# A change to a kernel

A Trainium2 kernel in raw Bass. Each change is traced through the code before it is run; then its result is given, and at the end why.

## The inputs

From the reference program:

~~~python
D_MODEL = 1024
BATCH = 1
SEQ = 256
DEPTH = 1
CHUNK = 64
Q_BLOCK = 128
EPS = 1e-6
FOX_HEADS = 4
FOX_DIM = 128
GDN_HEADS = 4
GDN_DK = 128
GDN_DV = 128
GDN_CONV = 4
SB_HEADS = 4
SB_DIM = 128
MEM_TOKENS = 256
MEM_HEADS = 4
MEM_DIM = 128
D_FF = 2816
FFN_CONV = 3
N_BRANCH = 3
FOX_W = FOX_HEADS * FOX_DIM
GDN_KW = GDN_HEADS * GDN_DK
GDN_VW = GDN_HEADS * GDN_DV
SB_W = SB_HEADS * SB_DIM
MEM_W = MEM_HEADS * MEM_DIM
IN_SPLITS = (
    FOX_W, FOX_W, FOX_W, FOX_HEADS,
    GDN_KW, GDN_KW, GDN_VW, GDN_HEADS, GDN_HEADS, GDN_VW,
    SB_W, SB_W, SB_W,
    N_BRANCH * D_MODEL,
)
N_IN = sum(IN_SPLITS)
D_MIX = D_MODEL
N_ATTN_HEADS = 8
ATTN_HEAD_DIM = 64
D_ATTN = N_ATTN_HEADS * ATTN_HEAD_DIM
D_POOL = D_MIX - D_ATTN
POOL_WINDOWS = (2, 4, 8, 16)
N_POOL_GROUPS = len(POOL_WINDOWS)
POOL_GROUP_DIM = D_POOL // N_POOL_GROUPS
D_IN = 3 * D_ATTN + D_POOL
MOBA_BLOCK = 256
MOBA_TOPK = 3
Q_CHUNK = 32
N_MEM = 256
XA_HEADS = 4
XA_HEAD_DIM = D_MODEL // XA_HEADS
def setup_inputs(seed=0):
    out = dict(first_inputs(seed))
    for name, value in second_inputs(seed + 1).items():
        if name != "x":
            out[name + "_2"] = value
    return out
def setup_inputs(seed=0):
    import zlib
    import numpy as np
    out = dict(_drawn_inputs(seed))
    spreads = {}
    factors = {'norm_mix': 3.277,
     'fox_qnorm': 8.0,
     'fox_knorm': 8.0,
     'gdn_onorm': 6.936,
     'gate_bias': 8.0,
     'norm_xq': 8.0,
     'norm_mem': 8.0,
     'mq_norm': 8.0,
     'mk_norm': 8.0,
     'norm_ffn': 12.602,
     'ffn_conv_b': 24.774,
     'ffn1_pre_g_2': 64.0,
     'ffn1_post_g_2': 64.0,
     'mix_pre_g_2': 48.081,
     'pool_scale_2': 56.432,
     'mix_post_g_2': 54.945,
     'xa_pre_g_2': 8.0,
     'mem_g_2': 6.633,
     'xa_post_g_2': 63.22,
     'ffn2_pre_g_2': 64.0,
     'ffn2_post_g_2': 64.0}
    for name, (base, spread) in spreads.items():
        noise = np.random.default_rng([zlib.crc32(name.encode()), seed]).standard_normal(out[name].shape)
        drawn = base * np.exp(spread * noise) if base else spread * noise
        out[name] = __import__('jax').numpy.asarray(drawn.astype(out[name].dtype))
    for name, factor in factors.items():
        out[name] = (out[name] * factor).astype(out[name].dtype)
    return out
~~~

## The kernel

This version passes the check below. Parts that the changes do not touch are left out, as marked.

~~~python
from contextlib import ExitStack
import numpy as np
import concourse.bass as bass
from concourse import mybir
F32 = mybir.dt.float32
F32R = mybir.dt.float32r
ALU = mybir.AluOpType
ACT = mybir.ActivationFunctionType
AX_X = mybir.AxisListType.X
P = 128
T = 256
NT = T // P
D = 1024
KD = D // P
HD = 128
NH = 4
DFF = 2816
KF = DFF // P
EPS = 1e-6
NEG = -1e30
CH = 64
RING = 3
LEAD = 2
# ... lines 24 to 32 left out
def param_columns():
    col, n = {}, 0
    for name, rows in [("norm_mix", 8), ("norm_xq", 8), ("norm_mem", 8), ("norm_ffn", 8), ("ffn1_pre_g_2", 8),
                       ("mix_pre_g_2", 8), ("xa_pre_g_2", 8), ("mem_g_2", 8), ("ffn2_pre_g_2", 8),
                       ("gdn_conv", 48), ("fox_qnorm", 1), ("fox_knorm", 1), ("gdn_onorm", 1),
                       ("mq_norm", 1), ("mk_norm", 1)]:
        col[name] = n
        n += rows
    first = n
    n = 128
    for name, rows in [("ffn_conv", 3 * 2 * KF), ("ffn_conv_b", 2 * KF), ("gate_bias", 24), ("pool_scale_2", 4)]:
        col[name] = n
        n += rows
    return col, first, n
class Plan:
# ... lines 48 to 54 stand in the diff
        self.number[(name, *args)] = self.count[engine]
        self.engine[name] = engine
    def take(self, user, banks, reader):
        self.bank_wait[user] = [r for r in dict.fromkeys(self.bank_read.get(b) for b in banks) if r]
        for b in banks:
            self.bank_read[b] = reader
def build_chunks(w):
    out = []
    def kpn(a):
        return a.rearrange("(k p) n -> p k n", p=P)
    def cols(name, c0, x, banks, evac, **k):
        out.append(dict(kind="A", srcs=[((0, 256), kpn(w[name][:, c0:c0 + 256]))], x=x, banks=banks, evac=evac, **k))
    turn = [0]
    def two_banks():
        turn[0] += 1
# ... lines 70 to 84 stand in the diff
    out.append(dict(kind="S", srcs=[((0, 8), kpn(w[win][:, GB:GB + 8])), ((8, 12), kpn(w[win][:, FF:FF + 4])),
                                    ((12, P), kpn(w[win][:, GZ:GZ + P - 12]))], x="x", banks=(2,), evac="rows"))
    for what, c0 in (("fq", FQ), ("fk", FK)):
# ... lines 88 to 90 left out
    for what, c0 in (("sq", SQ), ("sk", SK)):
# ... lines 92 to 96 left out
    for i in range(12):
        wide(win, GATES + 256 * i, "x", "add", to="gate", i=i)
    for br in BRANCHES:
        name = ("w_oa", "w_ob", "w_oc")[br]
# ... lines 101 to 121 stand in the diff
                b = 2 * (left % 4)
# ... lines 123 to 148 stand in the diff
def build_plan(chunks):
    pl = Plan()
    pl.chunks = chunks
# ... lines 152 to 158 stand in the diff
            for link_ in links:
                if i < len(link_):
                    place(link_[i])
        side[:] = [chain for chain in side if chain]
    def place(s):
        if callable(s):
            s()
        else:
            pl.add(*s)
    def drain():
        while side:
            hook()
    def split(c):
# ... lines 172 to 178 stand in the diff
        elif ch["x"] in ("x", "m1", "m2"):
# ... lines 180 to 188 stand in the diff
        if ch["kind"] in "AWOS":
            if "f" in ch:
                reader = ("cd", ch["i"]) if ch["f"] == 0 else ("ua" if ch["part"] == "up" else "ga", ch["f"], ch["i"])
            else:
                reader = end[ev]
# ... lines 194 to 210 stand in the diff
            pl.add("dve", "rows0")
        elif ev == "conv":
# ... lines 213 to 219 left out
        elif ev == "gate":
            pl.add("dve", "ga", ch["f"], ch["i"])
            late.append(("act", "fs", ch["f"], ch["i"]))
# ... lines 223 to 237 stand in the diff
                pl.add("act", "ca", i)
                pl.add("dve", "cd", i)
            rest = [("dve", "fm", f, i), ("act", "fh", f, i), ("dve", "fl", f, i)]
            if f == 0:
                late.extend([("act", "fs", f, i)] + rest)
            else:
# ... lines 244 to 261 stand in the diff
        ready[into] = ("nl", name)
    def hn(*jobs):
        links = [[("act", "hn_sq", jobs[0])]]
        for n, job in enumerate(jobs):
# ... lines 266 to 282 left out
    def attend(kind, h):
        lane = kind, h
        return [[("pe", "sc", *lane), ("dve", "sm", *lane), ("act", "ex", *lane), ("dve", "pn", *lane)],
                [("pe", "pt", *lane), ("act", "pc", *lane)],
                [("pe", "pv", *lane), ("act", "oc", *lane)] + ([] if kind == "fox" else [("dve", "ol", *lane)])]
# ... lines 288 to 291 left out
    pl.add("pool", "consts")
    pl.add("pe", "params")
# ... lines 294 to 300 stand in the diff
    for _ in range(7):
        mm(c)
# ... lines 303 to 313 left out
    for _ in range(4):
# ... lines 315 to 323 left out
    if not any(chain is b for chain in side):
        side.append(b)
    for _ in range(6):
# ... lines 327 to 330 left out
    if not any(chain is b for chain in side):
        side.append(b)
    for _ in range(2):
# ... lines 334 to 336 left out
    for _ in range(12):
# ... lines 338 to 341 left out
    drain()
    for nth, br in enumerate(BRANCHES):
# ... lines 344 to 364 left out
    ready["x"] = ("mixl",)
    pl.add("pool", "mem_load")
    mm(c)
# ... lines 368 to 381 stand in the diff
        mm(c)
        c += 1
    drain()
    side.append(hn("mq0", "mq1"))
    mm(c)
    norm_scale("mem_g_2")
# ... lines 388 to 463 stand in the diff
    assert c == n, (c, n)
    return pl
def two_blocks_kernel(nc, w, out):
    chunks = build_chunks(w)
    plan = build_plan(chunks)
    COL, n_first, n_cols = param_columns()
    with ExitStack() as fixed:
        def sb(name, shape, dt=F32, stack=fixed):
            return stack.enter_context(nc.sbuf_tensor(name, shape, dt))
# ... lines 473 to 478 left out
        ident = sb("ident", [P, P])
        ones = sb("ones", [P, P])
        cmask = sb("cmask", [P, NT, T])
        pcol = sb("pcol", [P, 3 * P])
        small = sb("small", [P, 64])
        eps = small[:, 0:1]
        ms = small[:, 32:34]
        rn = small[:, 34:36]
# ... lines 487 to 533 left out
        xs = sb("xs", [P, NT, D], stack=r2p)
        gain = sb("gain", [P, D], stack=r2p)
# ... lines 536 to 558 left out
        pin = sb("pin", [P, 4, T], stack=r5)
# ... lines 560 to 562 left out
        y5h = sb("y5h", [P, KD, T], F32R, stack=r5)
        y5l = sb("y5l", [P, KD, T], F32R, stack=r5)
        S5 = [sb(f"S5{i}", [P, 512], stack=r5) for i in range(2)]
        PT5 = [sb(f"PT5{i}", [P, 512], stack=r5) for i in range(2)]
        poolw = sb("poolw", [P, 4, P], stack=r5)
        win = sb("win", [P, 2, T], stack=r5)
# ... lines 569 to 574 stand in the diff
        def sem(name):
            return fixed.enter_context(nc.semaphore(name))
        pe_done, act_done, dve_done, pool_done = (sem(s) for s in ("pe_done", "act_done", "dve_done", "pool_done"))
        DONE = {"pe": pe_done, "act": act_done, "dve": dve_done, "pool": pool_done}
# ... lines 579 to 582 left out
        def at(name, *args):
            return plan.number[(name, *args)]
        landed, used = [], [0] * RING
        for c, ch in enumerate(chunks):
# ... lines 587 to 589 left out
        last = {ch["name"]: c for c, ch in enumerate(chunks) if ch["kind"] == "R"}
# ... lines 591 to 593 left out
        LAST_NORM = {last["ffn1_w_down_2"]: "ffn1_pre_g_2", last["w_out_2"]: "mix_pre_g_2", last["xa_wo_2"]: "xa_pre_g_2",
# ... lines 595 to 618 left out
        prow = gates[:, 0:3, 0:P]
        lev_tmp = [gates[:, 15, i * P:(i + 1) * P] for i in range(2)]
        xs1 = gates[:, 16:24, :].rearrange("p a b -> p (a b)").rearrange("p (t d) -> p t d", t=NT)
        BOTH = {"x": xhl, "m1": mhl, "m2": m2hl}
        XHL = {"x": (xh, xl), "m1": (mh, ml), "m2": (m2h, m2l), "ym": (y2h, y2l), "y5": (y5h, y5l),
# ... lines 624 to 626 left out
        NORM = {"norm_mix": (x, xh, xl), "norm_xq": (x, xh, xl), "norm_ffn": (x, xh, xl), "norm_mem": (memx, mh, ml),
# ... lines 628 to 631 left out
        def pcolumn(name, i=0):
            return pcol[:, COL[name] + i:COL[name] + i + 1]
        HN = {}
# ... lines 635 to 648 left out
        def lane(kind, h):
# ... lines 650 to 666 left out
        def _(sp):
# ... lines 668 to 683 left out
        def _(pool):
            linked = [0]
            def link(ins):
                linked[0] += 1
                ins.then_inc(pool_link, 1)
                pool.wait_ge(pool_link, linked[0])
            def select(outp, inp, pattern, base, cm, fill, op=ALU.is_ge):
                return pool.affine_select(out=outp, in_=inp, pattern=pattern, compare_op=op, fill=fill,
                                          base=base, channel_multiplier=cm)
# ... lines 693 to 731 left out
            def l_mask(t, l):
# ... lines 733 to 739 left out
                pool.tensor_tensor(gMs[l % 2][:, :, :], gM[:, :, :], lev[:, l, :].unsqueeze(1).to_broadcast([P, NH, P]),
                                   ALU.mult).then_inc(pool_done, 1)
            def mem_load():
                pool.wait_ge(dve_done, at("mixl", 3))
                pool.dma_start(memx[:, :, :], w["mem"].rearrange("(t p) d -> p t d", p=P)).then_inc(mem_in, 16)
                pool.memset(small[:, 60:61], 0.0).then_inc(pool_done, 1)
            def gain_load(i):
                if i:
                    pool.wait_ge(dve_done, at("post2", POSTS[i - 1], 1))
                else:
                    pool.wait_ge(dve_done, at("nl", "norm_ffn", 3))
                name = ("ffn1_post_g_2", "mix_post_g_2", "xa_post_g_2", "ffn2_post_g_2")[i]
                pool.dma_start(gain[:, :], w[name].to_broadcast([P, D])).then_inc(gains_in, 16)
                pool.memset(small[:, 61:62], 0.0).then_inc(pool_done, 1)
            def mem2_load():
                pool.wait_ge(dve_done, at("nd", "norm_mem", 1))
                pool.dma_start(memx[:, :, :], w["mem_2"].rearrange("(t p) d -> p t d", p=P)).then_inc(mem2_in, 16)
                pool.memset(small[:, 62:63], 0.0).then_inc(pool_done, 1)
            def pool_tables():
                pool.wait_ge(dve_done, at("nl", "mix_pre_g_2", 3))
                pool.dma_start(poolw[:, :, :], w["pool_w_2"].rearrange("(g c) d -> c g d", c=P)).then_inc(pw_in, 16)
# ... lines 761 to 769 left out
        def _(pe):
            def params():
# ... lines 772 to 778 stand in the diff
                slot, (Xh, Xl), b = c % RING, XHL[ch["x"]], ch["banks"]
                if part == 0:
# ... lines 781 to 787 stand in the diff
                if ch["kind"] in "SA":
                    if ch["kind"] == "S":
# ... lines 790 to 794 left out
                    for k in ks:
                        if k % 2 == 0 and part == 0 and c in plan.fresh and plan.fresh[c]:
                            pe.wait_ge(dve_done, at(*plan.fresh[c], k // 2))
# ... lines 798 to 808 stand in the diff
                                        skip_group_check=True)
                elif ch["kind"] == "O":
# ... lines 811 to 816 left out
                elif ch["kind"] == "V":
                    for kk in range(2 * part, 2 * part + 2):
                        k = 4 * ch["half"] + kk
                        if k % 2 == 0 and c in plan.fresh and plan.fresh[c]:
                            pe.wait_ge(dve_done, at(*plan.fresh[c], k // 2))
                        for t in range(NT):
                            for i, (v, a) in enumerate(((Xh, wh), (Xh, wl), (Xl, wh))):
# ... lines 824 to 837 stand in the diff
                pe.wait_ge(dve_done, at("nd", name, 1))
                for step in plan.bank_wait[("nt", name, j)]:
                    pe.wait_ge(DONE[plan.engine[step[0]]], at(*step))
# ... lines 841 to 847 stand in the diff
                for i in range(3):
                    ins = pe.matmul(bank(4 + i // 2)[0:4, (i % 2) * T:(i % 2 + 1) * T], ident[0:12, 4 * i:4 * i + 4], R12,
# ... lines 850 to 859 left out
            def hn_sum(job):
                dst, sq, rr, b, *_ = HN[job]
# ... lines 862 to 867 stand in the diff
                    pe.wait_ge(dve_done, at("hn_mul", HN_BEFORE[job]))
                pe.matmul(bank(b), ones[:, :], flat(sq[:]), start=True, stop=True).then_inc(pe_done, 1)
# ... lines 870 to 999 left out
            def pv(kind, h):
                s_, pt_, b, *_ = lane(kind, h)
                pe.wait_ge(act_done, at("pc", kind, h))
                if kind in ("mem", "xa", "moba", "fox"):
                    pe.wait_ge(act_done, at("copy", chunk_of({"mem": "mv", "xa": "xv1", "moba": "bv", "fox": "fv"}[kind], None)))
# ... lines 1005 to 1030 left out
                pe.matmul(bank(6)[:, 0:T], sv_[:, 0, h * HD:(h + 1) * HD], S1[:, 0:T], start=True, stop=False)
                pe.matmul(bank(6)[:, P:T], sv_[:, 1, h * HD:(h + 1) * HD], S1[:, T:T + P], start=False, stop=True).then_inc(pe_done, 1)
            def pl_mm(g):
# ... lines 1034 to 1042 stand in the diff
            linked = [0]
            def link(ins):
                linked[0] += 1
                ins.then_inc(act_link, 1)
                act.wait_ge(act_link, linked[0])
            nc.scalar.preload_act_table_set(LOG_EXP)
            def tables(phase):
                ins = nc.scalar.preload_act_table_set(LOG_EXP)
                act.activation(small[:, 59:60], eps, ACT.Copy).then_inc(act_done, 1)
            def hi(c):
# ... lines 1053 to 1055 left out
                act.activation(whi[c % RING][:, :], raw[c % RING][:, :], ACT.Copy).then_inc(act_done, 1)
            def ns(name, t):
                src, junk = NORM[name][0], (xs1 if name == "norm_mix" else xs)
# ... lines 1059 to 1064 left out
                if name in ("norm_xq", "norm_ffn", "ffn1_pre_g_2"):
                    act.wait_ge(dve_done, at("resid", LAST_ROWS[name], t))
                elif name in LAST_ROWS:
                    act.wait_ge(dve_done, at("post2", LAST_ROWS[name], t))
# ... lines 1069 to 1085 stand in the diff
                act.activation(ealog, alog, ACT.Exp)
                act.activation(EBR, GBR, ACT.Exp, scale=-1.0)
                link(act.activation(E2, W2, ACT.Abs))
                link(act.activation(E2, E2, ACT.Exp, scale=-1.0))
                act.activation(E2, E2, ACT.Ln, bias=1.0).then_inc(act_done, 1)
            def rows4():
                act.wait_ge(dve_done, at("rows3"))
                act.activation(EGC, gc[:, :], ACT.Exp)
                act.activation(ETAIL, TAIL, ACT.Exp).then_inc(act_done, 1)
            def cv_mul(c):
# ... lines 1096 to 1098 left out
                for m in range(2):
                    ins = act.activation(dst[:, 2 * (i % 2) + m, :], bank(chunks[c]["banks"][0])[:, m * T:(m + 1) * T], ACT.Copy,
                                         scale=pcolumn("gdn_conv", 3 * 12 + 2 * i + m))
# ... lines 1102 to 1113 left out
            def gzs():
# ... lines 1115 to 1117 left out
                act.activation(small[:, 59:60], eps, ACT.Copy).then_inc(act_done, 1)
            def gsig(br):
                g = gates[:, 8 * br:8 * br + 8, :]
                act.wait_ge(dve_done, at("add", chunk_of("gate", 11)))
# ... lines 1122 to 1129 left out
            def hn_r(job):
                dst, sq, rr, b, g, inv, f, gate = HN[job]
# ... lines 1132 to 1160 left out
            def ex(kind, h):
# ... lines 1162 to 1166 left out
                src = s_ if kind in ("fox", "moba") else bank(b)
                for t in range(NT):
                    ins = act.activation(s_[:, t * T:(t + 1) * T], src[:, t * T:(t + 1) * T], ACT.Exp, bias=nm[:, t:t + 1],
                                         scale=f, accum_out=rs[:, t:t + 1])
# ... lines 1171 to 1205 left out
            def z_oc(h):
                act.wait_ge(pe_done, at("z_o", h))
                act.activation(sq_[:, h, :], bank(6)[:, 0:T], ACT.Copy).then_inc(act_done, 1)
            def yh(br):
# ... lines 1210 to 1213 left out
                act.activation(ybh[br][:, :, :], (fq_, gq_, sq_)[br][:, :, :], ACT.Copy).then_inc(act_done, 1)
            def mixh(q):
                act.wait_ge(dve_done, at("mix", q))
                act.activation(xh[:, 2 * q:2 * q + 2, :], gates[:, 2 * q:2 * q + 2, :], ACT.Copy).then_inc(act_done, 1)
# ... lines 1218 to 1238 left out
                ins.then_inc(act_done, 1)
            def fh(f, i):
# ... lines 1241 to 1258 stand in the diff
            linked = [0]
            def link(ins):
                linked[0] += 1
                ins.then_inc(dve_link, 1)
                dve.wait_ge(dve_link, linked[0])
            def lo(c):
                dve.wait_ge(act_done, at("hi", c))
# ... lines 1266 to 1284 stand in the diff
                dve.tensor_copy(R12, bank(chunks[chunk_of("rows", None)]["banks"][0])[0:12, 0:T]).then_inc(dve_done, 1)
            def rows1():
# ... lines 1287 to 1290 left out
                dve.tensor_scalar(W2[:, 0, :], bank(5)[0:4, 0:T], fbias, -1.0, ALU.add, ALU.mult).then_inc(dve_done, 1)
            def rows3():
# ... lines 1293 to 1307 left out
                dve.tensor_tensor(TAIL.rearrange("h (j c) -> h j c", c=CH), gcv[:, :, CH - 1:CH].to_broadcast([4, T // CH, CH]), gcv,
                                  ALU.subtract).then_inc(dve_done, 1)
            def rows5():
                dve.wait_ge(act_done, at("rows4"))
                dve.tensor_tensor(BEGC, BETA, EGC, ALU.mult).then_inc(dve_done, 1)
# ... lines 1313 to 1323 left out
                        ins = dve.scalar_tensor_tensor(d, bank(chunks[c]["banks"][0])[:, m * T:(m + 1) * T - s],
                                                       pcolumn("gdn_conv", (3 - s) * 12 + 2 * i + m), d, ALU.mult, ALU.add)
# ... lines 1326 to 1328 left out
            def hn_mul(job):
                dst, sq, rr, b, g, inv, f, gate = HN[job]
# ... lines 1331 to 1378 left out
            def r_s(t, j):
                dve.wait_ge(pe_done, at("r_o", t, j))
                last = (j + 1) * CH - 1
# ... lines 1382 to 1410 left out
            def ol(kind, h):
# ... lines 1412 to 1438 left out
            def yl_(br):
                dve.wait_ge(act_done, at("yh", br))
                dve.tensor_tensor(ybl[br][:, :, :], (fq_, gq_, sq_)[br][:, :, :], ybh[br][:, :, :], ALU.subtract).then_inc(dve_done, 1)
# ... lines 1442 to 1447 left out
                    ins = dve.tensor_tensor(g, g, bank(ch["banks"][q]).rearrange("p (a b) -> p a b", a=2), ALU.mult)
# ... lines 1449 to 1455 left out
            def mixl(q):
                dve.wait_ge(act_done, at("mixh", q))
# ... lines 1458 to 1477 stand in the diff
                for s in (1, 2):
                    for a, c in enumerate(pair(0, i)):
                        for m in range(2):
                            d = CA[i % 2][:, a, m * T + s:(m + 1) * T]
                            ins = dve.scalar_tensor_tensor(d, bank(chunks[c]["banks"][0])[:, m * T:(m + 1) * T - s],
                                                           pcolumn("ffn_conv", (2 - s) * 2 * KF + a * KF + 2 * i + m), d,
                                                           ALU.mult, ALU.add)
# ... lines 1485 to 1487 left out
            def halves(c):
                b = chunks[c]["banks"][0]
                return banks[:, b:b + 2, :].rearrange("p m (h t) -> p m t h", h=2)
            def add(c):
                ch = chunks[c]
                dve.wait_ge(pe_done, at("mm", c, 1))
                i = 2 * ch["i"]
                if ch["to"] == "gate" and i == 0:
                    dve.wait_ge(pool_done, at("consts2"))
                dve.tensor_reduce(TO[ch["to"]][:, i:i + 2, :], halves(c), AX_X, ALU.add).then_inc(dve_done, 1)
            def ga(f, i):
# ... lines 1499 to 1502 left out
                dve.tensor_reduce(mat(CA[i % 2][:, 0, :]), halves(c), AX_X, ALU.add).then_inc(dve_done, 1)
            def ua(f, i):
                c = pair(f, i)[1]
                dve.wait_ge(pe_done, at("mm", c, 1))
                dve.tensor_reduce(mat(CA[i % 2][:, 1, :]), halves(c), AX_X, ALU.add).then_inc(dve_done, 1)
            def fm(f, i):
                dve.wait_ge(act_done, at("fs", f, i))
                dve.tensor_tensor(SG[i % 2][:, :], SG[i % 2][:, :], CA[i % 2][:, 1, :], ALU.mult).then_inc(dve_done, 1)
            def fl(f, i):
                dve.wait_ge(act_done, at("fh", f, i))
                dve.tensor_tensor(hl[:, 2 * i:2 * i + 2, :], mat(SG[i % 2]), hh[:, 2 * i:2 * i + 2, :], ALU.subtract).then_inc(dve_done, 1)
            def pl_win(g):
# ... lines 1515 to 1522 left out
                    cur = nxt
                link(dve.tensor_tensor(cur, cur, rcnt[:, g, :], ALU.mult))
# ... lines 1525 to 1531 stand in the diff
            run(dve, "dve", steps)
def kernel(**inputs):
# ... lines 1534 to 1537 left out
    col, _, n = param_columns()
    packed = np.zeros((3 * P, P), np.float32)
    for name, r in col.items():
        rows = flat.pop(name).reshape(-1, P)
# ... lines 1542 to 1553 left out
~~~

## The check

Each version is built for the chip and then run in the instruction-level simulator with its race detector on. The run must end, and the outputs must be finite and agree with the reference within bounds. A version can fail by a data race, a semaphore race, a deadlock, NaN or inf, wrong values, a read of memory that it has not written, or a refusal by the build. The simulator fills memory that was never written with NaN and refuses most reads of bytes that still belong to an earlier tile.

## Change 1, to the kernel above

~~~diff
--- before.py
+++ after.py
@@ -48,7 +48,7 @@
     def __init__(self):
         self.steps, self.number, self.engine = [], {}, {}
         self.count = {"pe": 0, "act": 0, "dve": 0, "pool": 0}
-        self.chunks, self.bank_read, self.bank_wait, self.ready, self.fresh = [], {}, {}, {}, {}
+        self.norm_base, self.chunks, self.bank_read, self.bank_wait, self.ready, self.fresh = {}, [], {}, {}, {}, {}
     def add(self, engine, name, *args):
         self.count[engine] += 1
         self.steps.append((engine, name, args))
@@ -70,15 +70,16 @@
         return (0, 1) if turn[0] % 2 else (2, 3)
     def wide(name, c0, x, evac, banks=None, **k):
         out.append(dict(kind="W", srcs=[((0, 256), kpn(w[name][:, c0:c0 + 256]))], x=x, banks=banks or two_banks(), evac=evac, **k))
-    def vals(name, c0, x, evac, **k):
-        banks = two_banks()
-        for half in range(2):
+    def vals(name, c0, x, evac, banks=None, halves=(0, 1), **k):
+        banks = banks or two_banks()
+        for half in halves:
             out.append(dict(kind="V", half=half, srcs=[((0, 512), kpn(w[name][512 * half:512 * half + 512, c0:c0 + 512]))],
                             x=x, banks=banks, evac=evac if half else None, **k))
-    def rows(name, n, x, evac):
-        for j in range(n):
-            out.append(dict(kind="R", j=j, last=j == n - 1, srcs=[((0, 1024), kpn(w[name][256 * j:256 * j + 256, :]))],
-                            x=x, banks=(4, 5, 6, 7), evac=evac if j == n - 1 else None, name=name))
+    def rows(name, n, x, evac, base, order=None):
+        for nth, j in enumerate(order or range(n)):
+            out.append(dict(kind="R", j=j, first=nth == 0, last=nth == n - 1,
+                            srcs=[((0, 1024), kpn(w[name][256 * j:256 * j + 256, :]))],
+                            x=x, banks=tuple(range(base, base + 4)), evac=evac if nth == n - 1 else None, name=name))
     win = "w_in"
     for i in range(6):
         cols(win, GQ + 256 * i, "x", (i % 2,), "conv", i=i)
@@ -101,21 +102,21 @@
         for i in range(2):
             out.append(dict(kind="O", srcs=[((0, 512), kpn(w[name][:, 512 * i:512 * i + 512]))], x="y%d" % br, br=br,
                             i=i, banks=(2 * i, 2 * i + 1), evac="gated"))
-    rows("w_out", 4, "x", "resid")
+    rows("w_out", 4, "x", "resid", 4)
     for i in range(2):
         wide("w_mkv", 256 * i, "m1", "add", to="mk", i=i)
     for i in range(2):
         wide("w_mq", 256 * i, "x", "add", to="mq", i=i)
     vals("w_mkv", 512, "m1", "vcopy", to="mv")
-    def xa_k(i):
-        wide("xa_wkv_2", 256 * i, "m2", "add", to="xk", i=i)
-    def xa_v(i):
-        vals("xa_wkv_2", 1024 + 512 * i, "m2", "vcopy", to="xv%d" % i)
+    def xa_k(i, banks=None):
+        wide("xa_wkv_2", 256 * i, "m2", "add", banks, to="xk", i=i)
+    def xa_v(i, banks=None):
+        vals("xa_wkv_2", 1024 + 512 * i, "m2", "vcopy", banks, to="xv%d" % i)
     xa_k(0)
     xa_k(1)
-    rows("w_mo", 2, "ym", "resid")
-    xa_k(2)
-    def ffn(f, gate, up, down, c_up):
+    rows("w_mo", 2, "ym", "resid", 0)
+    xa_k(2, (6, 7))
+    def ffn(f, gate, up, down, c_up, evac, base):
         for i in range(KF // 2):
             left = KF // 2 - 1 - i
             if f == 0:
@@ -123,26 +124,29 @@
                 cols(gate, 256 * i, "x", (b,), None, f=f, i=i, part="gate")
                 cols(up, c_up + 256 * i, "x", (b + 1,), "ffn", f=f, i=i, part="up")
             else:
-                b = 4 * (left % 2)
+                b = 4 * ((left + f - 1) % 2)
                 wide(gate, 256 * i, "x", "gate", (b, b + 1), f=f, i=i, part="gate")
                 wide(up, c_up + 256 * i, "x", "ffn", (b + 2, b + 3), f=f, i=i, part="up")
-        rows(down, KF // 2, "h%d" % f, "resid" if f == 0 else "post")
-    ffn(0, "w_up", "w_up", "w_down", DFF)
-    xa_k(3)
-    ffn(1, "ffn1_w_gate_2", "ffn1_w_up_2", "ffn1_w_down_2", 0)
-    xa_v(0)
+        rows(down, KF // 2, "h%d" % f, evac, base)
+    ffn(0, "w_up", "w_up", "w_down", DFF, "resid", 4)
+    xa_k(3, (2, 3))
+    ffn(1, "ffn1_w_gate_2", "ffn1_w_up_2", "ffn1_w_down_2", 0, "post", 4)
+    xa_v(0, (2, 3))
     win = "w_in_2"
-    vals(win, 1024, "x", "vcopy", to="bv")
-    for n, i in enumerate((0, 2, 1, 3)):
-        wide(win, 256 * i, "x", "add", to="qk", i=i)
+    turn[0] = 0
     for i in range(2):
         wide(win, 1536 + 256 * i, "x", "add", to="pin", i=i)
-    rows("w_out_2", 4, "y5", "post")
-    xa_v(1)
+    for i in (0, 2):
+        wide(win, 256 * i, "x", "add", to="qk", i=i)
+    vals(win, 1024, "x", "vcopy", to="bv")
+    for i in (1, 3):
+        wide(win, 256 * i, "x", "add", to="qk", i=i)
+    rows("w_out_2", 4, "y5", "post", 0, (2, 3, 0, 1))
+    xa_v(1, (4, 5))
     for i in range(4):
-        wide("xa_wq_2", 256 * i, "x", "add", to="xq", i=i)
-    rows("xa_wo_2", 4, "y5", "post")
-    ffn(2, "ffn2_w_gate_2", "ffn2_w_up_2", "ffn2_w_down_2", 0)
+        wide("xa_wq_2", 256 * i, "x", "add", ((6, 7), (0, 1), (2, 3), (0, 1))[i], to="xq", i=i)
+    rows("xa_wo_2", 4, "y5", "post", 0)
+    ffn(2, "ffn2_w_gate_2", "ffn2_w_up_2", "ffn2_w_down_2", 0, "post", 0)
     for c in out:
         c.setdefault("name", "")
     return out
@@ -152,7 +156,8 @@
     n = len(chunks)
     side, late = [], []
     ready = {f"y{br}": [("yl", br)] for br in range(3)}
-    ready["ym"] = [("ol", "mem", 2), ("ol", "mem", 3)]
+    for j in range(2):
+        ready["ym", j] = [("ol", "mem", 2 * j), ("ol", "mem", 2 * j + 1)]
     def hook():
         links = [chain.pop(0) for chain in side if chain]
         for i in range(max((len(link_) for link_ in links), default=0)):
@@ -172,7 +177,7 @@
         if c < n:
             pl.add("act", "hi", c)
             pl.add("dve", "lo", c)
-    def mm(c):
+    def mm(c, early=True, mid=()):
         ch = chunks[c]
         if ch["x"][0] == "h":
             pl.ready[c] = [("fl", int(ch["x"][1]), ch["j"])]
@@ -180,9 +185,12 @@
             pl.ready[c], pl.fresh[c] = [], ready[ch["x"]]
             if ch["kind"] != "V" or ch["half"]:
                 ready[ch["x"]] = None
+        elif ch["kind"] == "R":
+            pl.ready[c] = ready[ch["x"], ch["j"]]
         else:
             pl.ready[c] = ready[ch["x"]]
-        split(c + LEAD)
+        if early:
+            split(c + LEAD)
         ev = ch["evac"]
         end = {"conv": ("cv_add", c), "vcopy": ("copy", c), "add": ("add", c),
                "rows": ("rows0",), "gated": ("gated", c), "resid": ("resid", c), "post": ("post2", c)}
@@ -194,17 +202,25 @@
             pl.take(("mm", c, 0), ch["banks"], reader)
         elif ch["kind"] == "V" and ch["half"] == 0:
             pl.take(("mm", c, 0), ch["banks"], ("copy", c + 1))
-        elif ch["kind"] == "R" and ch["j"] == 0:
+        elif ch["kind"] == "R" and ch["first"]:
             e = c
             while not chunks[e]["last"]:
                 e += 1
-            pl.take(("mm", c, 0), ch["banks"], end[chunks[e]["evac"]][:1] + (e, 1))
+            for t in range(NT):
+                pl.take(("mm", c, t), ch["banks"][2 * t:2 * t + 2], end[chunks[e]["evac"]][:1] + (e, t))
         for s in late:
             pl.add(*s)
         late.clear()
         if ch["name"] in ("w_down", "ffn1_w_down_2", "ffn2_w_down_2") and ch["j"] == 1:
             pl.add("act", "tables", ch["name"])
         pl.add("pe", "mm", c, 0)
+        if ev == "resid":
+            pl.add("dve", "resid", c, 0)
+            norm_scale(norm_after(c), 0)
+        elif ev == "post":
+            post(c, 0)
+        for s in mid:
+            place(s)
         hook()
         pl.add("pe", "mm", c, 1)
         if ev == "rows":
@@ -223,15 +239,10 @@
         elif ev == "gated":
             pl.add("dve", "gated", c)
         elif ev == "resid":
-            for t in range(NT):
-                pl.add("dve", "resid", c, t)
+            pl.add("dve", "resid", c, 1)
+            norm_scale(norm_after(c), 1)
         elif ev == "post":
-            for t in range(NT):
-                pl.add("act", "post1", c, t)
-                pl.add("dve", "post0", c, 1 - t)
-            pl.add("act", "post_r", c)
-            for t in range(NT):
-                pl.add("dve", "post2", c, t)
+            post(c, 1)
         elif ev == "ffn":
             f, i = ch["f"], ch["i"]
             if f == 0:
@@ -244,18 +255,25 @@
                 pl.add("dve", "ua", f, i)
                 late.extend(rest)
         hook()
-    def norm(name, into="x"):
-        norm_scale(name)
-        norm_turn(name, into)
-    def norm_scale(name):
-        for t in range(NT):
+    def norm_after(c):
+        return {"w_out": "norm_xq", "w_mo": "norm_ffn", "w_down": "ffn1_pre_g_2", "ffn1_w_down_2": "mix_pre_g_2",
+                "w_out_2": "xa_pre_g_2", "xa_wo_2": "ffn2_pre_g_2", "ffn2_w_down_2": None}[chunks[c]["name"]]
+    def post(c, t):
+        pl.add("act", "post1", c, t)
+        pl.add("dve", "post0", c, t)
+        pl.add("act", "post_r", c, t)
+        pl.add("dve", "post2", c, t)
+        if norm_after(c):
+            norm_scale(norm_after(c), t)
+    def norm_scale(name, *ts):
+        for t in ts or range(NT):
             pl.add("act", "ns", name, t)
-        pl.add("act", "nr", name)
-        for t in range(NT):
+            pl.add("act", "nr", name, t)
             pl.add("dve", "nd", name, t)
-    def norm_turn(name, into="x"):
+    def norm_turn(name, base, into="x"):
+        pl.norm_base[name] = base
         for j in range(4):
-            pl.take(("nt", name, j), (j,), ("nl", name, j))
+            pl.take(("nt", name, j), (base + j,), ("nl", name, j))
             pl.add("pe", "nt", name, j)
             pl.add("act", "nh", name, j)
             pl.add("dve", "nl", name, j)
@@ -294,7 +312,7 @@
     pl.add("dve", "params_c")
     norm_scale("norm_mix")
     split(0)
-    norm_turn("norm_mix")
+    norm_turn("norm_mix", 4)
     split(1)
     pl.add("pool", "consts2")
     c = 0
@@ -368,14 +386,13 @@
     mm(c + 1)
     mm(c + 2)
     norm_scale("norm_mem")
-    side.append([[lambda: norm_turn("norm_mem", "m1")]])
+    side.append([[lambda: norm_turn("norm_mem", 0, "m1")]])
     mm(c + 3)
-    norm_scale("norm_xq")
     c += 4
     mm(c)
     mm(c + 1)
     c += 2
-    norm_turn("norm_xq")
+    norm_turn("norm_xq", 4)
     side.append(hn("mk0", "mk1"))
     pl.add("pool", "mem2_load")
     for _ in range(2):
@@ -388,76 +405,83 @@
     mm(c + 1)
     c += 2
     drain()
-    norm_turn("mem_g_2", "m2")
+    norm_turn("mem_g_2", 0, "m2")
     for lane in range(2):
         side.append(attend("mem", lane) + attend("mem", lane + 2))
     mm(c)
     mm(c + 1)
     c += 2
+    mm(c)
     drain()
-    mm(c)
     mm(c + 1)
     c += 2
-    norm_scale("norm_ffn")
     mm(c)
     c += 1
-    norm_turn("norm_ffn")
+    norm_turn("norm_ffn", 0)
     pl.add("pool", "gain_load", 0)
     for _ in range(KF + KF // 2):
         mm(c)
         c += 1
-    norm_scale("ffn1_pre_g_2")
     mm(c)
     c += 1
-    norm_turn("ffn1_pre_g_2")
+    norm_turn("ffn1_pre_g_2", 4)
     for _ in range(KF + KF // 2):
         mm(c)
         c += 1
     pl.add("pool", "gain_load", 1)
-    norm_scale("mix_pre_g_2")
     mm(c)
     mm(c + 1)
     c += 2
-    norm_turn("mix_pre_g_2")
+    norm_turn("mix_pre_g_2", 4)
     pl.add("pool", "pool_tables")
     for _ in range(4):
         mm(c)
         c += 1
     for lane in range(2):
-        side.append(sum((attend("moba", h) for h in range(lane, 8, 2)), []))
+        side.append([[]] + sum((attend("moba", h) for h in range(lane, 8, 2)), []))
+    pool_side = [[("dve", "pl_win", g)] for g in range(4)]
+    side.append(pool_side)
     for _ in range(4):
         mm(c)
         c += 1
+    while pool_side:
+        hook()
     for g in range(4):
-        pl.add("dve", "pl_win", g)
-        hook()
-    drain()
-    for g in range(4):
+        pl.take(("pl_mm", g), (2 + g % 2,), ("pl_l", g))
         pl.add("pe", "pl_mm", g)
         pl.add("act", "pl_h", g)
         pl.add("dve", "pl_l", g)
-    ready["y5"] = [("ol", "moba", 6), ("ol", "moba", 7), ("pl_l", 3)]
-    for _ in range(4):
-        mm(c)
-        c += 1
+    for j in range(2):
+        ready["y5", j] = [("ol", "moba", 4 * j + 2), ("ol", "moba", 4 * j + 3)]
+        ready["y5", 2 + j] = [("pl_l", 2 * j + 1)]
+    mm(c)
+    mm(c + 1)
+    drain()
+    mm(c + 2)
+    mm(c + 3)
+    c += 4
     pl.add("pool", "gain_load", 2)
-    norm_scale("xa_pre_g_2")
     mm(c)
     mm(c + 1)
     c += 2
-    norm_turn("xa_pre_g_2")
+    norm_turn("xa_pre_g_2", 0)
     for i in range(4):
         mm(c)
         c += 1
         if i < 2:
             side.append(attend("xa", i) + attend("xa", i + 2))
+    for j in range(4):
+        ready["y5", j] = [("ol", "xa", j)]
+    while any(("ol", "xa", 1) == s[1:] for chain in side for link_ in chain for s in link_):
+        hook()
+    mm(c)
+    mm(c + 1)
     drain()
-    ready["y5"] = [("ol", "xa", 2), ("ol", "xa", 3)]
-    for _ in range(4):
-        mm(c)
-        c += 1
+    mm(c + 2)
+    mm(c + 3)
+    c += 4
     pl.add("pool", "gain_load", 3)
-    norm("ffn2_pre_g_2")
+    norm_turn("ffn2_pre_g_2", 0)
     for _ in range(KF + KF // 2):
         mm(c)
         c += 1
@@ -569,6 +593,13 @@
         r5.close()
         r2p.close()
         dist = cmask
+        def row_banks(c, t):
+            b = chunks[c]["banks"][2 * t]
+            return banks[:, b:b + 2, :].rearrange("p a b -> p (a b)")
+        def pool_bank(g):
+            return bank(2 + g % 2)[:, 0:T]
+        def turned(name, k):
+            return bank(plan.norm_base[name] + k // 2)[:, (k % 2) * T:(k % 2 + 1) * T]
         banks = fixed.enter_context(nc.psum_tensor("banks", [P, 8, 512], F32))
         def bank(i):
             return banks[:, i, :]
@@ -772,7 +803,7 @@
                 pe.wait_ge(par_in, 16)
                 pe.wait_ge(pool_done, at("consts"))
                 for j in range(3):
-                    ins = pe.transpose(bank(4)[:, j * P:(j + 1) * P], prow[:, j, :], ident[:, :])
+                    ins = pe.transpose(bank(3)[:, j * P:(j + 1) * P], prow[:, j, :], ident[:, :])
                 ins.then_inc(pe_done, 1)
             def mm(c, part):
                 ch = chunks[c]
@@ -781,7 +812,8 @@
                     pe.wait_ge(dve_done, at("lo", c))
                     for step in plan.ready[c]:
                         pe.wait_ge(DONE[plan.engine[step[0]]], at(*step))
-                    for step in plan.bank_wait.get(("mm", c, 0), []):
+                for t in (part, 1) if ch["kind"] == "R" and part == 0 else (part,):
+                    for step in plan.bank_wait.get(("mm", c, t), []):
                         pe.wait_ge(DONE[plan.engine[step[0]]], at(*step))
                 n = width(ch)
                 wh, wl = (t[slot][:, :].rearrange("p (k n) -> p k n", n=n) for t in (whi, wlo))
@@ -798,11 +830,19 @@
                         for i, (a, v) in enumerate(((wh, Xh), (wh, Xl), (wl, Xh))):
                             ins = pe.matmul(o, a[:, k, cols_], v[:, k, :],
                                             start=(k == 0 and i == 0), stop=(k == KD - 1 and i == 2))
+                elif ch["kind"] == "W" and c in plan.fresh and plan.fresh[c]:
+                    both = BOTH[ch["x"]]
+                    for k in range(4 * part, 4 * part + 4):
+                        if k % 2 == 0:
+                            pe.wait_ge(dve_done, at(*plan.fresh[c], k // 2))
+                        for m in range(2):
+                            pe.matmul(bank(b[m]), wh[:, k, m * P:(m + 1) * P], both[:, k, :, :].rearrange("p a t -> p (a t)"),
+                                      start=(k == 0), stop=(k == KD - 1), skip_group_check=True)
+                            ins = pe.matmul(bank(b[m])[:, 0:T], wl[:, k, m * P:(m + 1) * P], Xh[:, k, :], start=False,
+                                            stop=(k == KD - 1), skip_group_check=True)
                 elif ch["kind"] == "W":
                     o, both = bank(b[part]), BOTH[ch["x"]]
                     for k in range(KD):
-                        if k % 2 == 0 and part == 0 and c in plan.fresh and plan.fresh[c]:
-                            pe.wait_ge(dve_done, at(*plan.fresh[c], k // 2))
                         pe.matmul(o, wh[:, k, part * P:(part + 1) * P], both[:, k, :, :].rearrange("p a t -> p (a t)"),
                                   start=(k == 0), stop=(k == KD - 1), skip_group_check=True)
                         ins = pe.matmul(o[:, 0:T], wl[:, k, part * P:(part + 1) * P], Xh[:, k, :], start=False, stop=(k == KD - 1),
@@ -824,14 +864,18 @@
                                 ins = pe.matmul(bank(b[t]), v[:, k, t * P:(t + 1) * P], a[:, kk, :],
                                                 start=(k == 0 and i == 0), stop=(k == KD - 1 and i == 2))
                 else:
-                    k = 2 * ch["j"] + part
                     if ch["name"] == "w_out" and part == 0:
                         pe.wait_ge(dve_done, at("mixl", ch["j"]))
-                    for t in range(NT):
-                        for nb in range(2):
-                            for i, (v, a) in enumerate(((Xh, wh), (Xh, wl), (Xl, wh))):
-                                ins = pe.matmul(bank(b[2 * t + nb]), v[:, k, t * P:(t + 1) * P], a[:, part, nb * 512:(nb + 1) * 512],
-                                                start=(k == 0 and i == 0), stop=(ch["last"] and part == 1 and i == 2))
+                    for half in range(2):
+                        t, q = (part, half) if ch["last"] else (half, part)
+                        for kk in (0, 1) if ch["last"] else (q,):
+                            k = 2 * ch["j"] + kk
+                            for nb in (q,) if ch["last"] else (0, 1):
+                                for i, (v, a) in enumerate(((Xh, wh), (Xh, wl), (Xl, wh))):
+                                    ins = pe.matmul(bank(b[2 * t + nb]), v[:, k, t * P:(t + 1) * P],
+                                                    a[:, kk, nb * 512:(nb + 1) * 512],
+                                                    start=(ch["first"] and kk == 0 and i == 0),
+                                                    stop=(ch["last"] and kk == 1 and i == 2))
                 ins.then_inc(pe_done, 1)
             def nt(name, j):
                 src = xs1 if name == "norm_mix" else xs
@@ -841,7 +885,8 @@
                 for k in range(2):
                     for t in range(NT):
                         kt = 2 * j + k
-                        ins = pe.transpose(bank(j)[:, k * T + t * P:k * T + (t + 1) * P], src[:, t, kt * P:(kt + 1) * P], ident[:, :])
+                        ins = pe.transpose(bank(plan.norm_base[name] + j)[:, k * T + t * P:k * T + (t + 1) * P],
+                                           src[:, t, kt * P:(kt + 1) * P], ident[:, :])
                 ins.then_inc(pe_done, 1)
             def rows0p():
                 pe.wait_ge(dve_done, at("rows0"))
@@ -862,6 +907,8 @@
                 pe.wait_ge(act_done, at("hn_sq", job))
                 if job == "gq0":
                     pe.wait_ge(dve_done, at("rows7"))
+                if job == "mk0":
+                    pe.wait_ge(dve_done, at("nl", "norm_xq", 3))
                 if job == "go0":
                     pe.wait_ge(dve_done, at("r_s", 1, 1))
                 elif job in HN_BEFORE:
@@ -1034,9 +1081,9 @@
                 pe.wait_ge(dve_done, at("pl_win", g))
                 if g == 0:
                     pe.wait_ge(pw_in, 16)
-                    pe.wait_ge(dve_done, at("ol", "moba", 6))
-                    pe.wait_ge(dve_done, at("ol", "moba", 7))
-                pe.matmul(bank(4 + g)[:, 0:T], poolw[:, g, :], pin[:, g, :], start=True, stop=True).then_inc(pe_done, 1)
+                for step in plan.bank_wait[("pl_mm", g)]:
+                    pe.wait_ge(DONE[plan.engine[step[0]]], at(*step))
+                pe.matmul(pool_bank(g), poolw[:, g, :], pin[:, g, :], start=True, stop=True).then_inc(pe_done, 1)
             run(pe, "pe", locals())
         @block.scalar
         def _(act):
@@ -1069,17 +1116,18 @@
                 if name in NORM_BEFORE:
                     act.wait_ge(pe_done, at("nt", NORM_BEFORE[name], 3))
                 act.activation(junk[:, t, :], src[:, t, :], ACT.Square, accum_out=ms[:, t:t + 1]).then_inc(act_done, 1)
-            def nr(name):
+            def nr(name, t):
                 act.wait_ge(pool_done, at("consts"))
-                link(act.activation(rn, ms, ACT.Ln, bias=eps, scale=1.0 / D))
-                act.activation(rn, rn, ACT.Exp, scale=-0.5).then_inc(act_done, 1)
+                link(act.activation(rn[:, t:t + 1], ms[:, t:t + 1], ACT.Ln, bias=eps, scale=1.0 / D))
+                act.activation(rn[:, t:t + 1], rn[:, t:t + 1], ACT.Exp, scale=-0.5).then_inc(act_done, 1)
             def nh(name, j):
                 act.wait_ge(pe_done, at("nt", name, j))
                 act.wait_ge(dve_done, at("params_c"))
                 gname = name
                 for k in range(2):
                     kt = 2 * j + k
-                    ins = act.activation(NORM[name][1][:, kt, :], bank(j)[:, k * T:(k + 1) * T], ACT.Copy, scale=pcolumn(gname, kt))
+                    ins = act.activation(NORM[name][1][:, kt, :], turned(name, kt), ACT.Copy,
+                                         scale=pcolumn(gname, kt))
                 ins.then_inc(act_done, 1)
             def rows2():
                 act.wait_ge(dve_done, at("rows1"))
@@ -1241,18 +1289,15 @@
                 act.wait_ge(dve_done, at("fm", f, i))
                 act.activation(hh[:, 2 * i:2 * i + 2, :], mat(SG[i % 2]), ACT.Copy).then_inc(act_done, 1)
             def post1(c, t):
-                act.wait_ge(pe_done, at("mm", c, 1))
-                if t:
-                    act.wait_ge(dve_done, at("post0", c, 1))
+                act.wait_ge(pe_done, at("mm", c, t))
                 junk = XHL[chunks[c]["x"]][0][:, 4 * t:4 * t + 4, :].rearrange("p a b -> p (a b)")
-                act.activation(junk, banks[:, 4 + 2 * t:6 + 2 * t, :].rearrange("p a b -> p (a b)"), ACT.Square,
-                               accum_out=ms[:, t:t + 1]).then_inc(act_done, 1)
-            def post_r(c):
-                link(act.activation(rn, ms, ACT.Ln, bias=eps, scale=1.0 / D))
-                act.activation(rn, rn, ACT.Exp, scale=-0.5).then_inc(act_done, 1)
+                act.activation(junk, row_banks(c, t), ACT.Square, accum_out=ms[:, t:t + 1]).then_inc(act_done, 1)
+            def post_r(c, t):
+                link(act.activation(rn[:, t:t + 1], ms[:, t:t + 1], ACT.Ln, bias=eps, scale=1.0 / D))
+                act.activation(rn[:, t:t + 1], rn[:, t:t + 1], ACT.Exp, scale=-0.5).then_inc(act_done, 1)
             def pl_h(g):
                 act.wait_ge(pe_done, at("pl_mm", g))
-                act.activation(y5h[:, 4 + g, :], bank(4 + g)[:, 0:T], ACT.Copy, scale=pcolumn("pool_scale_2", g)).then_inc(act_done, 1)
+                act.activation(y5h[:, 4 + g, :], pool_bank(g), ACT.Copy, scale=pcolumn("pool_scale_2", g)).then_inc(act_done, 1)
             run(act, "act", locals())
         @block.vector
         def _(dve):
@@ -1266,19 +1311,18 @@
                 dve.tensor_tensor(wlo[c % RING][:, :], raw[c % RING][:, :], whi[c % RING][:, :], ALU.subtract).then_inc(dve_done, 1)
             def params_c():
                 dve.wait_ge(pe_done, at("params"))
-                link(dve.tensor_copy(pcol[:, :], bank(4)[:, 0:3 * P]))
+                link(dve.tensor_copy(pcol[:, :], bank(3)[:, 0:3 * P]))
                 dve.tensor_scalar(gsc, pcolumn("fox_qnorm"), float(HD) ** -0.5, None, ALU.mult).then_inc(dve_done, 1)
             def nd(name, t):
                 dst = xs1 if name == "norm_mix" else xs
-                dve.wait_ge(act_done, at("nr", name))
+                dve.wait_ge(act_done, at("nr", name, t))
                 dve.tensor_scalar(dst[:, t, :], NORM[name][0][:, t, :], rn[:, t:t + 1], None, ALU.mult).then_inc(dve_done, 1)
             def nl(name, j):
                 dve.wait_ge(act_done, at("nh", name, j))
                 _, h_, l_ = NORM[name]
                 for k in range(2):
                     kt = 2 * j + k
-                    ins = dve.scalar_tensor_tensor(l_[:, kt, :], bank(j)[:, k * T:(k + 1) * T], pcolumn(name, kt), h_[:, kt, :],
-                                                   ALU.mult, ALU.subtract)
+                    ins = dve.scalar_tensor_tensor(l_[:, kt, :], turned(name, kt), pcolumn(name, kt), h_[:, kt, :], ALU.mult, ALU.subtract)
                 ins.then_inc(dve_done, 1)
             def rows0():
                 dve.wait_ge(pe_done, at("mm", chunk_of("rows", None), 1))
@@ -1458,20 +1502,16 @@
                 dve.tensor_tensor(xl[:, 2 * q:2 * q + 2, :], gates[:, 2 * q:2 * q + 2, :], xh[:, 2 * q:2 * q + 2, :],
                                   ALU.subtract).then_inc(dve_done, 1)
             def resid(c, t):
-                dve.wait_ge(pe_done, at("mm", c, 1))
-                dve.tensor_tensor(x[:, t, :], x[:, t, :], banks[:, 4 + 2 * t:6 + 2 * t, :].rearrange("p a b -> p (a b)"),
-                                  ALU.add).then_inc(dve_done, 1)
+                dve.wait_ge(pe_done, at("mm", c, t))
+                dve.tensor_tensor(x[:, t, :], x[:, t, :], row_banks(c, t), ALU.add).then_inc(dve_done, 1)
             def post0(c, t):
-                dve.wait_ge(pe_done, at("mm", c, 1))
-                if t == 0:
-                    dve.wait_ge(act_done, at("post1", c, 0))
+                dve.wait_ge(act_done, at("post1", c, t))
                 dve.wait_ge(pe_done, at("nt", LAST_NORM[c], 3))
                 dve.wait_ge(gains_in, 16 * (POSTS.index(c) + 1))
                 f = 0.5 if chunks[c]["name"] in ("ffn1_w_down_2", "ffn2_w_down_2") else 1.0
-                dve.scalar_tensor_tensor(xs[:, t, :], banks[:, 4 + 2 * t:6 + 2 * t, :].rearrange("p a b -> p (a b)"),
-                                         f, gain[:, :], ALU.mult, ALU.mult).then_inc(dve_done, 1)
+                dve.scalar_tensor_tensor(xs[:, t, :], row_banks(c, t), f, gain[:, :], ALU.mult, ALU.mult).then_inc(dve_done, 1)
             def post2(c, t):
-                dve.wait_ge(act_done, at("post_r", c))
+                dve.wait_ge(act_done, at("post_r", c, t))
                 dve.scalar_tensor_tensor(x[:, t, :], xs[:, t, :], rn[:, t:t + 1], x[:, t, :], ALU.mult, ALU.add).then_inc(dve_done, 1)
             def cd(i):
                 dve.wait_ge(act_done, at("ca", i))
@@ -1525,7 +1565,7 @@
                 dve.tensor_tensor(pin[:, g, :], cur, pin[:, g, :], ALU.subtract).then_inc(dve_done, 1)
             def pl_l(g):
                 dve.wait_ge(act_done, at("pl_h", g))
-                dve.scalar_tensor_tensor(y5l[:, 4 + g, :], bank(4 + g)[:, 0:T], pcolumn("pool_scale_2", g), y5h[:, 4 + g, :],
+                dve.scalar_tensor_tensor(y5l[:, 4 + g, :], pool_bank(g), pcolumn("pool_scale_2", g), y5h[:, 4 + g, :],
                                          ALU.mult, ALU.subtract).then_inc(dve_done, 1)
             steps = dict(locals())
             steps["yl"] = yl_
~~~

### Trace

1. Hunks in order.
- `Plan` gains `norm_base`.
- `vals` and `rows` take banks, base and order; R chunks carry `first`. `rows("w_out_2", 4, "y5", "post", 0, (2, 3, 0, 1))` is the only one with a changed order.
- `xa_k`, `xa_v` and `xq` get explicit banks, and `ffn` bank parity depends on `f`. The `w_in_2` chunks are reordered.
- `ready["ym", j]` and `ready["y5", j]` become per row chunk.
- `mm` takes banks per t for R chunks, and emits `resid` or `post` for t=0 between parts 0 and 1.
- `norm_scale`, `nr` and `post_r` work per t. `norm_turn` gets a base.
- The schedule changes for mem, moba, pool and xa.
- PE: params go to bank 3, W chunks get a fresh path, and the R loop is split by t on the last chunk. `pl_mm` uses banks 2/3.
- ACT and DVE: `post1`, `post0`, `post2`, `resid`, `nh` and `nl` use the new banks and waits.

2. R loop, non-last chunk. `t, q = (half, part)`, `kk in (q,)`, `nb` in 0,1: part 0 does k=2j for both t, part 1 does k=2j+1. `start=(ch["first"] and kk == 0 and i == 0)` fires once for each of the four banks. Last chunk: `t, q = (part, half)`, kk 0 and 1, nb=q. Part 0 completes banks b[0] and b[1]; part 1 completes b[2] and b[3]. `stop` falls on kk=1, i=2. The sums are complete and each bank is opened once, with order (2,3,0,1) as well, because `first` follows position rather than j.

3. Does `resid(c, 0)` read finished banks? `row_banks(c, 0)` is b[0], b[1], and the wait is `at("mm", c, 0)`. PE's matmuls complete in program order, so the increment on the last one covers them. PE then writes b[2] and b[3], which are other banks. No collision here.

4. Bank takes for R: t=0 takes banks[0:2] and t=1 takes banks[2:4]. The first chunk's part 0 writes all four, and `for t in (part, 1) if ch["kind"] == "R" and part == 0` waits for both lists. Covered.

5. FFN banks: f=1, left=0 gives b=0, and rows are on base 4. f=2, left=0 gives (0+1)%2=1, so b=4, and rows are on base 0. The middle trip f=2, left=5 gives 6%2=0, b=0. The alternation holds.

6. W fresh path: part 0 does k=0..3 and part 1 k=4..7, both m, with waits `k // 2` = 0..3. Start at k=0 opens both banks, and `add` waits `at("mm", c, 1)`. The values agree with the ordinary path.

7. Row readiness. `ym`: chunk j reads heads 2j and 2j+1, and both `ol` are waited. `y5` moba: chunk j reads k=2j, 2j+1, heads 4j..4j+3; lanes run 0,2,4,6 and 1,3,5,7, so `ol` of 4j+2 and 4j+3 follow the earlier ones on DVE. Chunk 2 waits `pl_l` 1 and chunk 3 waits `pl_l` 3, for k=4,5 and 6,7. xa: head j is k=2j, 2j+1. All consistent.

8. Norm per t: is rn[:,0] overwritten early? Post order for t=0 is `post1`, `post0`, `post_r`, `post2`, then `ns`, `nr`, `nd`. `ns` waits `at("post2", LAST_ROWS[name], t)`, so `nr` rewrites rn[:,0] only after `post2` read it. xs[:,0] is likewise read by `post2` before `ns` uses it as junk. The t=1 column is disjoint.

9. `norm_xq` is now scaled inside the last `w_out` chunk, for t=0 before the hook that emits `nt("norm_mem", j)`. `ns("norm_xq", 0)` overwrites xs[:,0]. If `NORM_BEFORE` names norm_mem (its line is left out), ACT waits for `nt` 3, which PE issues after mm(c,0). Those `nt` need only `nd("norm_mem", 1)` and readers of banks 0 to 3, placed earlier, and not the later `nh`. No cycle shows.

10. `post1(c, t)` now runs for t=0 before `mm(c, 1)` is done. Its lines are `act.wait_ge(pe_done, at("mm", c, t))`, then `junk = XHL[chunks[c]["x"]][0][:, 4 * t:4 * t + 4, :]`, written in full by `act.activation(junk, row_banks(c, t), ACT.Square, ...)`. Before the change the wait was for `at("mm", c, 1)`, when all reads of Xh had ended. Is junk still dead at t=0? That depends on which k the last chunk's part 1 reads.
- `ffn1_w_down_2`, last j=10: part 1 reads k=20,21; junk is k=0..3. Disjoint. `ffn2_w_down_2` is the same.
- `xa_wo_2`, last j=3: k=6,7 against junk 0..3. Disjoint.
- `w_out_2`, order (2,3,0,1), last j=1: `k = 2 * ch["j"] + kk` gives k=2,3. Part 1 reads `v[:, k, t * P:(t + 1) * P]` with t=1: y5h[:, 2:4, 128:256]. Junk for t=0 is y5h[:, 0:4, 0:256]. These overlap.

11. Is anything ordering the two in step 10? The ACT write waits only for mm(c,0). PE's mm(c,1) for this chunk has part=1, so it skips the `lo` and `ready` waits; `plan.bank_wait.get(("mm", c, 1), [])` is empty for it, since takes are made on the first chunk (j=2) only. The plan emits `post(c, 0)` between the parts, but on other engines; `drain()` ran before j=0, so the hook between adds no PE wait. Engines are ordered only by semaphores, as the Trainium skill's architecture page says. So PE reading y5h k=2,3 and ACT writing squares there are unordered, on every schedule.

12. Remaining places. `pl_mm` uses banks 2 and 3 in turn through `take`, so g=2 waits `pl_l` 0. Params in bank 3 are read by `params_c`, and the norm_mix turn uses 4..7. `while pool_side: hook()` pops one link a call and ends. The moba and hn lane banks are in left-out lines; nothing is claimed for them.

13. The unordered write of `post1(c, 0)` against `mm(c, 1)` on the last `w_out_2` chunk is certain from the printed lines. The wrong y5h values it could bring would come later than the race report. No earlier deadlock or build fault was found. The forecast is a data race on y5h[:, 2:4, 128:256].

Verdict before the run: it fails with a data race (chance of passing: 4 in 100).

### Result

The version failed with a data race.

~~~text
RaceCondition: Single-core race (core 0)
WRITE(y5h) without proper synchronization with prior op READ(y5h) which is PE instruction #5102, but this WRITE is only synchronized with PE instructions through #5094.
Prior Instruction I-6313 :  PE Matmult out=[dt.float32@banks_set+1536:[[4096, 128], [1, 512]]] in=[dt.float32r@wlo2_set+512:[[2048, 128], [1, 512]], dt.float32r@y5h_set+640:[[2048, 128], [1, 128]]] start_tensor_calc=False stop_tensor_calc=False tile_size=(128, 128) tile_position=(0, 0) 
Current Instruction I-9294 : ACT Activation wait:S[pe_done]>=418 out=[dt.float32r@y5h_set:[[2048, 128], [1, 1024]], dt.float32@small_set+32:[[64, 128], [1, 1]]] in=[dt.float32@banks_set:[[4096, 128], [1, 1024]], 0, 1, 0] func=ActivationFunctionType.Square  update:S[act_done]++1
~~~

## Trying a fix

Step 10 found it. `y5h_set+640` is k=2, t=1; `wlo2_set+512` into bank 3 is the kk=0, nb=1 product. The `Square` waits only `pe_done` 418. Junk must avoid k=2,3: k=4..7 were consumed by chunks j=2 and 3, so the two slots swap for `w_out_2`.

~~~diff
--- before.py
+++ after.py
@@ -1291,5 +1291,6 @@
             def post1(c, t):
                 act.wait_ge(pe_done, at("mm", c, t))
-                junk = XHL[chunks[c]["x"]][0][:, 4 * t:4 * t + 4, :].rearrange("p a b -> p (a b)")
+                q = 1 - t if chunks[c]["name"] == "w_out_2" else t
+                junk = XHL[chunks[c]["x"]][0][:, 4 * q:4 * q + 4, :].rearrange("p a b -> p (a b)")
                 act.activation(junk, row_banks(c, t), ACT.Square, accum_out=ms[:, t:t + 1]).then_inc(act_done, 1)
             def post_r(c, t):
~~~

For `w_out_2`, t=0 now writes k=4..7, whose matmuls and `pl_l` reads precede `mm(c, 0)`; t=1 writes k=0..3 after `mm(c, 1)`. The other two users keep disjoint slots, and no count or allocation changes. The remaining risk is a later fault hidden by this stop, likely in the xa phase or the `ffn2` banks, whose lane lines are left out. The printed lines there show none. Chance of passing: 85 in 100.

The patched version passed the check.

The pass means that the simulator's check found no race, no deadlock and no value out of bounds; the patched version was not run on a chip. The patch cures the fault, adds no wait and gives up no overlap, but the name test ties it to the chunk order. Making t=0 wait for `at("mm", c, 1)` would also do, and cost overlap. "The other two users" is false: three other row projections end in `post`, namely `ffn1_w_down_2`, `xa_wo_2` and `ffn2_w_down_2`, and all three keep disjoint slots. The forecast's "likely" risk rested on left-out lane lines.

## Why change 1 failed

Engines are ordered only through semaphores, as the Trainium skill's architecture page says, so a scratch output needs the same ordering as any other write. Before the change, `post1` waited for `at("mm", c, 1)`, after every read of y5h by the `w_out_2` chunks, and that protected the unchanged `junk` line in any chunk order. On a chip the squares could enter the matmul as activations (not run).

The trace in hindsight. The forecast was right, and for the reported cause. Steps 10 and 11 decided it, and both hold.

Step 9 rested on the left-out `NORM_BEFORE` line, and step 12 left the lane banks unclaimed. The patched version keeps these parts and passes, which settles both as far as the simulator's check goes. The trace named no second fault, and the run showed none.

To carry over. When a wait is narrowed from the end of a step to its first part, check every write behind it, throwaway outputs included, against what the remaining part still reads or writes, and every read behind it against what that part still writes. Compute those indices with the new loop order, since a reordered chunk list can move the last reads into the scratch region.
